# A change to a kernel

A Trainium2 kernel in raw Bass. Each change is traced through the code before it is run; then its result is given, and at the end why.

## The inputs

From the reference program:

~~~python
D_MODEL = 1024
BATCH = 1
SEQ = 256
DEPTH = 2
N_MIXERS = 2
N_A_LAYERS = (DEPTH + 1) // 2
N_B_LAYERS = DEPTH // 2
RMS_EPS = 1e-6
RWKV_HEAD = 64
RWKV_HEADS = D_MODEL // RWKV_HEAD
LORA_DECAY = 64
LORA_AAA = 64
LORA_GATE = 160
RWKV_GN_EPS = 64e-5
N_SHIFT = 6
RET_HEADS = 4
RET_QK = D_MODEL // RET_HEADS
RET_V = 2 * RET_QK
RET_CHUNK = 128
ROPE_BASE = 10000.0
D_FF = 2816
N_EXPERTS = 8
TOP_K = 2
D_FF_EXPERT = 3584
kernel_name = "hybrid_rwkv7_retnet_moe"
_drawn_inputs = setup_inputs
def setup_inputs(seed: int = 0) -> dict:
    key = jax.random.key(seed)
    ks = iter(jax.random.split(key, 48))
    D = D_MODEL
    NA, NB = N_A_LAYERS, N_B_LAYERS
    H, N = RWKV_HEADS, RWKV_HEAD
    def nrm(shape, scale):
        return jax.random.normal(next(ks), shape, jnp.float32) * scale
    def uni(shape, lo, hi):
        return jax.random.uniform(next(ks), shape, jnp.float32, lo, hi)
    inp = {}
    inp["x"] = nrm((BATCH, SEQ, D), 1.0)
    inp["norm_mix"] = 1.0 + nrm((DEPTH, D), 0.02)
    inp["norm_ffn"] = 1.0 + nrm((DEPTH, D), 0.02)
    inp["norm_final"] = 1.0 + nrm((D,), 0.02)
    inp["a_mu"] = uni((NA, N_SHIFT, D), 0.0, 1.0)
    inp["a_wr"] = nrm((NA, D, D), D ** -0.5)
    inp["a_wk"] = nrm((NA, D, D), D ** -0.5)
    inp["a_wv"] = nrm((NA, D, D), D ** -0.5)
    inp["a_wo"] = nrm((NA, D, D), D ** -0.5)
    inp["a_w0"] = uni((NA, D), -6.0, 1.0)
    inp["a_w1"] = nrm((NA, D, LORA_DECAY), D ** -0.5)
    inp["a_w2"] = nrm((NA, LORA_DECAY, D), 0.1 * LORA_DECAY ** -0.5)
    inp["a_a0"] = nrm((NA, D), 0.1)
    inp["a_a1"] = nrm((NA, D, LORA_AAA), D ** -0.5)
    inp["a_a2"] = nrm((NA, LORA_AAA, D), 0.1 * LORA_AAA ** -0.5)
    inp["a_g1"] = nrm((NA, D, LORA_GATE), D ** -0.5)
    inp["a_g2"] = nrm((NA, LORA_GATE, D), LORA_GATE ** -0.5)
    inp["a_kk"] = 0.85 + nrm((NA, D), 0.05)
    inp["a_ka"] = 1.0 + nrm((NA, D), 0.05)
    inp["a_rk"] = nrm((NA, H, N), 0.1)
    inp["a_gn_w"] = 1.0 + nrm((NA, D), 0.02)
    inp["a_gn_b"] = nrm((NA, D), 0.02)
    inp["b_wq"] = nrm((NB, D, RET_HEADS * RET_QK), D ** -0.5)
    inp["b_wk"] = nrm((NB, D, RET_HEADS * RET_QK), D ** -0.5)
    inp["b_wv"] = nrm((NB, D, RET_HEADS * RET_V), D ** -0.5)
    inp["b_wg"] = nrm((NB, D, RET_HEADS * RET_V), D ** -0.5)
    inp["b_wo"] = nrm((NB, RET_HEADS * RET_V, D), (RET_HEADS * RET_V) ** -0.5)
    inp["f_w1"] = nrm((NA, D, D_FF), D ** -0.5)
    inp["f_w3"] = nrm((NA, D, D_FF), D ** -0.5)
    inp["f_w2"] = nrm((NA, D_FF, D), D_FF ** -0.5)
    inp["m_router"] = nrm((NB, D, N_EXPERTS), D ** -0.5)
    inp["m_w1"] = nrm((NB, N_EXPERTS, D, D_FF_EXPERT), D ** -0.5)
    inp["m_w3"] = nrm((NB, N_EXPERTS, D, D_FF_EXPERT), D ** -0.5)
    inp["m_w2"] = nrm((NB, N_EXPERTS, D_FF_EXPERT, D), D_FF_EXPERT ** -0.5)
    return inp
def setup_inputs(seed=0):
    import zlib
    import numpy as np
    out = dict(_drawn_inputs(seed))
    spreads = {}
    factors = {'norm_final': 2.992, 'a_w1': 4.64, 'a_w2': 4.962}
    for name, (base, spread) in spreads.items():
        noise = np.random.default_rng([zlib.crc32(name.encode()), seed]).standard_normal(out[name].shape)
        drawn = base * np.exp(spread * noise) if base else spread * noise
        out[name] = __import__('jax').numpy.asarray(drawn.astype(out[name].dtype))
    for name, factor in factors.items():
        out[name] = (out[name] * factor).astype(out[name].dtype)
    return out
~~~

## The kernel

This version passes the check below. Parts that the changes do not touch are left out, as marked.

~~~python
import math
from contextlib import ExitStack
import numpy as np
import concourse.bass as bass
from concourse import mybir
F32 = mybir.dt.float32
F32R = mybir.dt.float32r
I32 = mybir.dt.int32
ALU = mybir.AluOpType
ACT = mybir.ActivationFunctionType
AX = mybir.AxisListType
P = 128
D = 1024
T = 256
KT = D // P
TT = T // P
EPS = 1e-6
GN_EPS = 64e-5
NH, HN = 16, 64
NP = NH // 2
CH = 64
NC = T // CH
LEVELS = 6
# ... lines 24 to 29 left out
SLOT = 4096
R_UNIT = 1024
R_RING = 8
R_UNITS = 3 * KT
UNIT = 2048
RING = 6
# ... lines 36 to 56 left out
Q_COLS = Q_LEV + (LEVELS - 1) * 64
def const_tables():
# ... lines 59 to 75 left out
    for lv in range(LEVELS):
        b = 2 << lv
        same = (r // b) == (k // b)
        low = same & (r % b >= b // 2) & (k % b < b // 2)
        up = same & (k % b >= b // 2) & (r % b < b // 2)
        if lv == 0:
            q[:, Q_LOW0:Q_LOW0 + 64], q[:, Q_UP0:Q_UP0 + 64] = low, up
        else:
            q[:, Q_LEV + 64 * (lv - 1):Q_LEV + 64 * lv] = low | (r == k)
# ... lines 85 to 97 left out
def build(nc, x, consts, qconsts, tabs, params, rows, rstream, pstream, mstream, out):
    ctx = ExitStack()
    with ctx:
        def sb(name, cols, dt=F32):
            return ctx.enter_context(nc.sbuf_tensor(name, [P, cols], dt))
# ... lines 103 to 111 stand in the diff
        workr = sb("workr", WORK, F32R)
        h = sb("h", TT * D)
        cst = sb("cst", C_COLS)
        par = sb("par", P_COLS)
        small = sb("small", 256)
        route = sb("route", 384)
        itab = sb("itab", 16, I32)
        sent = nc.dram_tensor("sent", ((NI + 1) * P, D), F32, kind="Internal").ap()
# ... lines 120 to 128 stand in the diff
        def pair(i):
            n = i % (M_PAIRS if i >= PRE else PAIRS)
            base, at = (pairs_r, n * 2 * UNIT) if n < PAIRS else (workr, 12288 + (n - PAIRS) * 2 * UNIT)
            return base[:, at:at + UNIT], base[:, at + UNIT:at + 2 * UNIT]
        def vec(v, k):
            return par[:, v * KT + k:v * KT + k + 1]
# ... lines 135 to 150 stand in the diff
        BKh = blk(8, 2).rearrange("p (n c k) -> p n c k", n=NP, c=NC)
        UV = blk(12, 2).rearrange("p (c h v) -> p c h v", c=NC, h=NH)
        gtok = blk(14).rearrange("p (t d) -> p t d", t=TT)
        vtok_r = blk(15).rearrange("p (t d) -> p t d", t=TT)
        AR = blk(16, 2).rearrange("p (n c x t) -> p n c x t", n=NP, c=NC, x=2)
        ygT = fm(blk(16))
        Qm = [blk(n).rearrange("p (h t) -> p h t", h=NH) for n in (4, 5, 8, 9)]
        def place(hd):
            return 8 * (hd // 8) + 4 * (hd % 2) + (hd // 2) % 4
        sets = []
        for n in (6, 10):
            whole = blk(n, 2)
            part = [whole[:, i * 1024:(i + 1) * 1024] for i in range(4)]
# ... lines 164 to 176 stand in the diff
        lora2, gate2a, gate2b = (lora_sb[:, 768 + n * D:768 + (n + 1) * D] for n in range(3))
        wo2 = blk(6, 2)
        gC = small[:, 64:96]
        bon = small[:, 96:128].rearrange("p (t h) -> p t h", t=TT)
# ... lines 181 to 187 left out
        def wk(a, n, dims="", base=work, **sizes):
            v = base[:, a:a + n]
            return v.rearrange(f"p ({dims}) -> p {dims}", **sizes) if dims else v
        sq0 = blk(8).rearrange("p (t d) -> p t d", t=TT)
        xn_ = wk(0, 2048, "t d", t=TT)
        uT2 = [None] + [wk(a, 4096, "k x t", workr, k=KT, x=2) for a in (17408, 2048)]
# ... lines 194 to 225 left out
        yh, yl = (wk(a, 1024, base=workr) for a in (20480, 21504))
        hot = wk(11264, 256, "t s", t=TT)
        hot1 = wk(11520, 256, "t s", t=TT)
        hotT = wk(11776, 256, base=workr)
        fetched = [xn_[:, 0, :], xn_[:, 1, :], wk(7168, 1024), wk(10240, 1024)]
        hg = wk(22528, 1024)
        actTh, actTl = (wk(a, 1024, "b g s", workr, b=2, g=4) for a in (8192, 9216))
# ... lines 233 to 245 left out
        s_gr = sem("gain_row_stored")
        s_gm = sem("gained_residual_ready")
        s_rr = sem("routing_root_ready")
        s_dg = sem("root_diagonals_ready")
# ... lines 250 to 255 stand in the diff
        s_wo = [sem(f"rwkv_output_weights_{c}") for c in range(2)]
        s_wf = sem("rwkv_output_weights_used")
        s_u = sem("normed_tile_ready")
        s_dx = sem("token_difference_ready")
        s_pad = sem("normed_pad_zeroed")
        s_mx = [sem(f"mix_{n}_tile_ready") for n in "rwkvag"]
# ... lines 262 to 266 left out
        s_w = [sem(f"weights_{i}") for i in range(RING)]
# ... lines 268 to 280 left out
        s_pj = sem("projection_ready")
        s_pe = sem("projection_stored")
        s_kkr = sem("kk_raw_ready")
        s_sq = sem("kk_squared")
        s_pz = sem("pool_zeroed")
        s_g = sem("cumulated_decay_ready")
# ... lines 287 to 348 left out
        s_w3 = sem("moe_w3_product_ready")
        s_m1 = sem("moe_silu_ready")
        s_ma = sem("moe_act_ready")
        s_ye = sem("expert_output_stored")
        s_fin = sem("final_ready")
# ... lines 354 to 360 stand in the diff
                5: [("B", 0, 0), ("B", 1, 0), ("B", 2, 0), ("B", 3, 0), ("Q", 0, 1)]}
        for lv in range(1, LEVELS):
            jobs += [("W", 0, lv)] + fill[lv] + [("T", 0, lv)] * (lv < LEVELS - 1) + [("R", 0, lv)]
        jobs += [("Q", 1, 0)]
        jobs += [("W", 1, 1), ("Q", 1, 1), ("T", 1, 1), ("X", 0, 0), ("R", 1, 1),
# ... lines 366 to 375 left out
        before = {j: next((i for i in reversed(jobs[:n]) if slot_of[i] == slot_of[j]), None) for n, j in enumerate(jobs)}
        stores = {"V": "a", "B": "a", "T": "a", "R": "a", "Y": "a", "M": "d", "N": "d", "Z": "d", "Q": "d", "W": "d", "S": "d",
                  "X": "ad", "U": "ad", "G": "ad"}
        count = {}
        for who in "ad":
            mine = [j for j in jobs if who in stores[j[0]] and j[0] != "G"]
            count.update({(j, who): n + 1 for n, j in enumerate(mine)})
# ... lines 383 to 388 left out
        def jbank(job, half=None):
# ... lines 390 to 426 left out
        def _(sp):
            for t in range(TT):
                sp.dma_start(hv[:, t, :], x[:, t, :]).then_inc(s_x[t], 16)
            for i in range(R_UNITS):
# ... lines 431 to 440 left out
                elif n == KT - 1:
                    sp.wait_ge(s_pj, J_K + 4)
                elif KT <= n < 2 * KT - 1:
                    sp.wait_ge(s_rt, n - KT + 1)
                elif n == 2 * KT - 1:
                    sp.wait_ge(s_pj, J_RB + 2)
                k, w = i % KT, (2, 4, 6)[i // KT]
                sp.dma_start(r_unit(i).rearrange("p (c n) -> p c n", c=2),
                             rstream[w:w + 2, :, k * 512:(k + 1) * 512].rearrange("c p n -> p c n")
                             ).then_inc(s_ra[i % R_RING], 16)
# ... lines 451 to 457 left out
            for i in (0, 1, 4, 5, 2, 3):
                if i == 2:
                    sp.wait_ge(s_acc, 3)
                sp.dma_start(unit(i), pstream[i]).then_inc(s_w[i % RING], 16)
            peeled = (PRE - RING) % RING
            for i in range(RING, RING + peeled):
                sp.wait_ge(s_lo, i - RING + 1)
                sp.dma_start(unit(i), pstream[i]).then_inc(s_w[i % RING], 16)
            with sp.Fori(0, (PRE - RING - peeled) // RING) as g:
                for j in range(RING):
                    i = RING + peeled + j
                    sp.wait_ge(s_lo, g * RING + (i - RING + 1))
                    sp.dma_start(unit(i), pstream[bass.ds(g * RING + i, 1), :, :].rearrange(
                        "a p n -> p (a n)")).then_inc(s_w[i % RING], 16)
            with sp.Fori(0, NE * E_UNITS // RING) as g:
                for j in range(RING):
                    i = PRE + j
                    sp.wait_ge(s_lo, g * RING + (i - RING + 1))
                    sp.dma_start(unit(i), mstream[bass.ds(g * RING + j, 1), :, :].rearrange(
                        "a p n -> p (a n)")).then_inc(s_w[i % RING], 16)
            sp.wait_ge(s_tabr, 1)
            extras = sp.value_load(itab[0:1, 0:1], min_val=0, max_val=EXTRA)
            for n in range(EXTRA):
                with sp.If(extras > n):
                    e = sp.value_load(itab[0:1, n + 1:n + 2], min_val=0, max_val=NE - 1)
                    base = PRE + (NE + n) * E_UNITS
                    with sp.Fori(0, E_UNITS // RING) as g:
                        for j in range(RING):
                            i = base + j
                            sp.wait_ge(s_lo, g * RING + (i - RING + 1))
                            sp.dma_start(unit(i), mstream[bass.ds(e * E_UNITS + g * RING + j, 1), :, :]
                                         .rearrange("a p n -> p (a n)")).then_inc(s_w[i % RING], 16)
# ... lines 490 to 499 left out
        def _(pool):
            chain = [0]
            def link(ins):
                chain[0] += 1
                ins.then_inc(p_step, 1)
                pool.wait_ge(p_step, chain[0])
# ... lines 506 to 515 stand in the diff
                                    gC.rearrange("p (n c) -> p n c", c=NC)[:, :, 0:NC - 1].unsqueeze(3).to_broadcast(
                                        [P, NP, NC - 1, P]), ALU.mult).then_inc(s_BKh, 1)
            pool.wait_ge(s_pz, 1)
            for c in range(NC):
                if c % 2 == 0:
# ... lines 521 to 523 left out
                if c == 2:
# ... lines 525 to 527 left out
                    seeds, eye = sets[1]["seeds"], qc[:, Q_EYE:Q_EYE + 64]
# ... lines 529 to 531 left out
                nc.gpsimd.tensor_copy(UV[r0:r0 + 64, c], vtok_r[r0:r0 + 64, c // 2, :].rearrange(
                    "p (h v) -> p h v", h=NH)).then_inc(s_uv, 1)
# ... lines 534 to 537 left out
            v4 = vtok_r.rearrange("p t (h v) -> p (t h) v", h=NH)
# ... lines 539 to 542 left out
            nc.gpsimd.tensor_tensor(gtok, gtok, gnw.unsqueeze(1).to_broadcast([P, TT, D]), ALU.mult).then_inc(s_cb, 1)
# ... lines 544 to 546 left out
            nc.gpsimd.tensor_tensor(y0, y0, gsum.unsqueeze(2).to_broadcast([P, NH, HN]), ALU.subtract).then_inc(s_gc0, 1)
# ... lines 548 to 579 left out
        def _(a):
# ... lines 581 to 584 left out
            def norm_squares():
# ... lines 586 to 589 left out
                act_f(sd[:, 0:2], rstd[:, 0:2], ACT.Sqrt).then_inc(s_sd, 1)
# ... lines 591 to 595 left out
            def root(n):
                a.wait_ge(s_ms, n + 1)
                act_f(sd[:, 2 * n:2 * n + 2], rstd[:, 2 * n:2 * n + 2], ACT.Sqrt).then_inc(s_sd, 1)
            def norm_high(n, v, c):
                a.wait_ge(s_nt, turns_for(n, c))
                for k in range(4 * c, 4 * c + 4):
                    act_f(uT2[n][:, k, 0, :], turned(n, k), ACT.Copy, scale=vec(v, k)).then_inc(s_uTa, 1)
            def split(i):
                a.wait_ge(s_w[i % RING], 16 * (i // RING + 1))
                if i >= PAIRS:
                    a.wait_ge(s_pu, i - PAIRS + 1)
                act_f(pair(i)[0], unit(i), ACT.Copy).then_inc(s_hi, 1)
            norm_squares()
            a.dma_start(cst[:, C_TRI:], consts[:, C_TRI:]).then_inc(s_rc, 16)
            a.dma_start(qc, qconsts).then_inc(s_q, 16)
            a.dma_start(gnw, rows[0:1, :].to_broadcast([P, D])).then_inc(s_q, 16)
            a.dma_start(gnb, rows[1:2, :].to_broadcast([P, D])).then_inc(s_q, 16)
            def take(j):
                a.wait_ge(s_pj, j + 1)
                return ps[:, j % 8, :]
            def store(j, dst, q, function=ACT.Copy):
# ... lines 617 to 634 stand in the diff
                for j, dst, v in ((J_WA + 2 * q, dT, V_W0), (J_WA + 2 * q + 1, aT, V_A0)):
                    b = take(j)
                    for i in range(2):
                        k = 2 * q + i
                        ins = act_f(fm(dst)[:, k, :], b[:, i * T:(i + 1) * T], ACT.Sigmoid, bias=vec(v, k))
                    ins.then_inc(s_pe, 1)
            a.wait_ge(s_g, 1)
            act_f(giT, gT, ACT.Exp, scale=math.exp(-0.5)).then_inc(s_gi, 1)
            a.wait_ge(s_gi, 1)
            act_f(gT, gT, ACT.Exp, scale=-math.exp(-0.5)).then_inc(s_ge, 1)
            for q in range(2):
                store(J_RB + q, rT, 2 + q)
            for q in range(4):
                b = take(J_G + q)
                act_f(gtok[:, q % 2, (q // 2) * 512:(q // 2 + 1) * 512], b, ACT.Copy).then_inc(s_pe, 1)
            for j in jobs:
                kind, c, n = j
                up = 64 * (1 - c % 2)
                if "a" in stores[kind]:
                    a.wait_ge(*made(j))
                    if kind == "V":
                        act_f(vtok_r[:, c // 4, c % 4 * T:(c % 4 + 1) * T], jbank(j, 0)[:, 0:T], ACT.Copy).then_inc(s_ja, 1)
                    elif kind == "B":
                        act_f(BKT[:, 2 * c:2 * c + 2, 0:NC - 1, :].rearrange("p n c k -> p n (c k)"),
                              jbank(j).rearrange("p (n s) -> p n s", n=2)[:, :, 0:(NC - 1) * P], ACT.Copy).then_inc(s_ja, 1)
                    elif kind in "TR":
                        act_f(sets[c][kind].rearrange("p c n s -> p (c n s)"), jbank(j), ACT.Copy).then_inc(s_ja, 1)
                    elif kind == "X":
                        act_f(Xst[0:64].rearrange("p n v -> p (n v)"), jbank(j, 0)[0:64, :], ACT.Copy).then_inc(s_ja, 1)
                    elif kind == "U":
                        act_f(UV[up:up + 64, c, 0::2, :], jbank(j, 0)[up:up + 64, :].rearrange("p (n v) -> p n v", n=NP),
                              ACT.Copy).then_inc(s_ja, 1)
                    elif kind == "Y":
                        act_f(yS[:, c].rearrange("p (n x) v -> p x n v", x=2),
                              jbank(j).rearrange("p (x n v) -> p x n v", x=2, n=NP), ACT.Copy).then_inc(s_ja, 1)
                    elif kind == "G":
                        act_f(ygT[:, 0:4, c * P:(c + 1) * P], jbank(j, 0).rearrange("p (k s) -> p k s", k=4),
                              ACT.Copy).then_inc(s_ygT, 1)
# ... lines 673 to 677 left out
                if number[j] == gn_root_after or j == ("Y", 1, 0):
                    a.wait_ge(s_gv, 1 if number[j] == gn_root_after else 2)
                    act_f(gsd, gvar, ACT.Sqrt).then_inc(s_gs, 1)
# ... lines 681 to 690 left out
            def ffn_high(f):
                a.wait_ge(s_fa, f + 1)
                act_f(hTh[:, f, :], a32[:, f % 2, :], ACT.Copy).then_inc(s_fah, 1)
            a.wait_ge(s_nil, 1)
            for f in range(FT):
# ... lines 696 to 698 left out
                act_f(low2[:, f % 2], hidden_banks(f)[:, :, T:2 * T], ACT.Copy).then_inc(s_fc, 1)
# ... lines 700 to 727 left out
            def o_deviation(t):
                a.wait_ge(s_om, t + 1)
                act_f(rsd[:, 4 * t:4 * t + 4], rss[:, 4 * t:4 * t + 4], ACT.Sqrt).then_inc(s_or, 1)
            for j in rjobs:
                kind, i, who = j
                bank = ps[:, rnum[j[:2]] % 8, :]
                if kind == "o":
# ... lines 735 to 739 left out
                    act_f(osq, bank, ACT.Square, accum_out=rss[:, i:i + 1]).then_inc(s_oss, 1)
                    if i == 3:
                        o_deviation(0)
                elif kind in "vg":
# ... lines 744 to 749 left out
                    act_f(dst[:, i % 2, (i // 2) * 512:(i // 2 + 1) * 512], bank,
                          ACT.Copy if kind == "v" else ACT.Silu, scale=sd[:, 4 + i % 2:5 + i % 2]).then_inc(s_rA, 1)
                elif kind == "t":
                    t, kg = i // 4, i % 4
                    a.wait_ge(s_rj, rnum[j[:2]] + 1)
                    act_f(ogTh[:, 4 * kg:4 * kg + 4, t * P:(t + 1) * P], bank.rearrange("p (k s) -> p k s", k=4),
                          ACT.Copy).then_inc(s_rA, 1)
# ... lines 757 to 760 left out
            def split_first(i):
                a.wait_ge(s_w[i % RING], 16 * (i // RING + 1))
                act_f(pair(i)[0], unit(i), ACT.Copy).then_inc(s_hi, 1)
            def routing_gain(c):
                a.wait_ge(s_nt, turns_for(3, c))
                for k in (4 * c, 4 * c + 1):
                    act_f(uT3[:, k, :], turned(3, k), ACT.Copy, scale=vec(V_NF1, k)).then_inc(s_uTa, 1)
            a.wait_ge(s_gn, 1)
            act_f(grow.rearrange("p (b n) -> p b n", b=2), ps[:, 2:4, :], ACT.Copy).then_inc(s_gr, 1)
# ... lines 770 to 780 left out
            for t in range(TT):
                act_f(xn_[:, t, :], xn_[:, t, :], ACT.Copy, scale=sd[:, 6 + t:7 + t]).then_inc(s_xn, 1)
# ... lines 783 to 785 left out
            def gathered_high(before):
                for g in range(2):
                    a.wait_ge(s_xg, before + g + 1)
                    act_f(xeTh[:, 4 * g:4 * g + 4, :], ps[:, 2 + g, :].rearrange("p (k s) -> p k s", k=4),
                          ACT.Copy).then_inc(s_xh, 1)
            def store_output(items):
# ... lines 792 to 794 left out
                act_f(ysb[:, 512:1024], ps[:, 5, :], ACT.Copy).then_inc(s_ye, 1)
# ... lines 796 to 799 left out
            def item(e, last, first=False):
                def split_e(lo, hi):
                    for n in range(lo, hi):
                        i = PRE + n
                        a.wait_ge(s_w[i % RING], e * (16 * E_UNITS // RING) + 16 * (i // RING + 1))
                        a.wait_ge(s_pu, e * E_UNITS + (i - M_PAIRS + 1))
                        act_f(pair(i)[0], unit(i), ACT.Copy).then_inc(s_hi, 1)
                def act_high(i):
                    a.wait_ge(s_gp, e * FJ + (i + 1))
                    act_f(actTh[:, i % 2], ps[:, 6 + i % 2, :].rearrange("p (g s) -> p g s", g=4),
                          ACT.Copy).then_inc(s_ga, 1)
# ... lines 811 to 847 left out
            for c in range(2):
                a.wait_ge(s_lo6, c + 1)
                act_f(yh[:, c * 512:(c + 1) * 512], ps[:, 4 + c, :], ACT.Copy).then_inc(s_yh, 1)
# ... lines 851 to 857 left out
            act_f(sd[:, 8:10], rstd[:, 8:10], ACT.Sqrt).then_inc(s_sd, 1)
            a.wait_ge(s_hg, 1)
            a.wait_ge(s_fr5, 1)
            act_f(xn_[:, 0, :], hg, ACT.Copy, scale=sd[:, 8:9]).then_inc(s_fin0, 1)
        @block.vector
        def _(v):
# ... lines 864 to 874 left out
            def norm_low(n, vn, c):
                for k in range(4 * c, 4 * c + 4):
                    v.wait_ge(s_uTa, 8 * (n - 1) + 2 * (k // 2) + 2)
                    V.scalar_tensor_tensor(out=uT2[n][:, k, 1, :], in0=turned(n, k), scalar=vec(vn, k),
                                           in1=uT2[n][:, k, 0, :].bitcast(F32), op0=ALU.mult,
                                           op1=ALU.subtract).then_inc(s_uTd, 1)
# ... lines 881 to 900 left out
            def split(i):
                v.wait_ge(s_hi, i + 1)
                V.tensor_tensor(pair(i)[1], unit(i), pair(i)[0].bitcast(F32), ALU.subtract).then_inc(s_lo, 1)
# ... lines 904 to 911 left out
            def normed(k):
                if k % 2 == 0:
                    v.wait_ge(s_nt, k // 2 + 1)
                V.scalar_tensor_tensor(out=uP[:, k, 1:T + 1], in0=ps[:, 4 + k // 2, (k % 2) * T:(k % 2 + 1) * T],
                                       scalar=vec(V_NM0, k), in1=rrow0, op0=ALU.mult, op1=ALU.mult).then_inc(s_u, 1)
            def difference(k):
                v.wait_ge(s_u, k + 1)
                V.tensor_tensor(dxT[:, k, :], uP[:, k, 0:T], uP[:, k, 1:T + 1], ALU.subtract).then_inc(s_dx, 1)
            def mixed(n, k):
                v.wait_ge(s_dx, k + 1)
                V.scalar_tensor_tensor(out=mix[n][:, k, :], in0=dxT[:, k, :], scalar=vec(V_MU + n, k),
                                       in1=uP[:, k, 1:T + 1], op0=ALU.mult, op1=ALU.add).then_inc(s_mx[n], 1)
# ... lines 924 to 929 left out
                mixed(MA, k)
            for n in (MG, MR, MV):
                for k in range(KT):
                    mixed(n, k)
            v.wait_ge(s_pe, J_K + 4)
# ... lines 935 to 941 stand in the diff
            v.wait_ge(s_pe, J_WA + 7)
# ... lines 943 to 948 stand in the diff
            link(V.scalar_tensor_tensor(out=kmT, in0=kmT, scalar=1.0, in1=kT, op0=ALU.add, op1=ALU.mult))
            link(V.tensor_tensor(aT, kkT, aT, ALU.mult))
            c4 = lambda z: z.rearrange("p (n c t) -> p n c t", n=NP, c=NC)
            v.wait_ge(s_gi, 1)
            for o in range(2):
                for pos, src in ((o, kmT), (1 - o, aT)):
                    V.tensor_tensor(BK[:, :, o::2, pos, :], c4(src)[:, :, o::2, :], c4(giT)[:, :, o::2, :],
# ... lines 956 to 959 left out
            V.tensor_copy(gC.unsqueeze(2), gT.rearrange("p (c t) -> p c t", t=CH)[:, :, CH - 1:CH])
            v.wait_ge(s_pe, J_G + 4)
            V.scalar_tensor_tensor(out=A3[:, :, 0, 1:CH], in0=c3(kkT)[:, :, 1:CH], scalar=-1.0,
                                   in1=c3(gT)[:, :, 0:CH - 1], op0=ALU.mult, op1=ALU.mult).then_inc(s_AR, 1)
            V.tensor_scalar(A3[:, :, 0, 0:1], c3(kkT)[:, :, 0:1], -1.0, None, ALU.mult).then_inc(s_AR, 1)
            v.wait_ge(s_pe, J_RB + 2)
            V.tensor_tensor(A3[:, :, 1, :], c3(rT), c3(gT), ALU.mult).then_inc(s_AR, 1)
            def bonus():
                v.wait_ge(s_AR, 3)
                for k in range(KT):
                    ins = V.scalar_tensor_tensor(out=fm(rT)[:, k, :], in0=fm(rT)[:, k, :], scalar=vec(V_RK, k),
                                                 in1=fm(kmT)[:, k, :], op0=ALU.mult, op1=ALU.mult)
# ... lines 972 to 1017 left out
            for j in jobs:
# ... lines 1019 to 1027 left out
                elif kind in "MN":
# ... lines 1029 to 1031 left out
                    else:
                        V.tensor_tensor(s["Rf"], b3, wide(Q_UP0, 16), ALU.mult)
                        V.tensor_tensor(s["Mf"], b3, wide(Q_MU, 16), ALU.mult).then_inc(s_jd, 1)
                        if c == 0:
                            v.wait_ge(s_jd, count[j, "d"])
# ... lines 1037 to 1041 left out
                elif kind == "X":
                    V.tensor_copy(Xst[64:128].rearrange("p n v -> p (n v)"), jbank(j, 1)[64:128, :]).then_inc(s_jd, 1)
                elif kind == "U":
                    up = 64 * (1 - c % 2)
                    V.tensor_copy(UV[up:up + 64, c, 1::2, :],
                                  jbank(j, 1)[up:up + 64, :].rearrange("p (n v) -> p n v", n=NP)).then_inc(s_jd, 1)
                elif kind == "S":
# ... lines 1049 to 1052 left out
                    else:
# ... lines 1054 to 1056 left out
                        V.tensor_tensor(new, St[3], b3, ALU.add).then_inc(s_jd, 1)
# ... lines 1058 to 1077 left out
            def ffn_low(f):
                v.wait_ge(s_fah, f + 1)
                V.tensor_tensor(hTl[:, f, :], a32[:, f % 2, :], hTh[:, f, :].bitcast(F32),
                                ALU.subtract).then_inc(s_fal, 1)
# ... lines 1082 to 1115 left out
            for j in rjobs:
# ... lines 1117 to 1119 left out
                bank = ps[:, rnum[j[:2]] % 8, :]
# ... lines 1121 to 1153 left out
            def gated_low(i):
# ... lines 1155 to 1157 left out
                V.tensor_tensor(ogTl[:, 4 * kg:4 * kg + 4, to],
                                ps[:, rnum["t", i] % 8, :].rearrange("p (k s) -> p k s", k=4),
                                ogTh[:, 4 * kg:4 * kg + 4, to].bitcast(F32), ALU.subtract).then_inc(s_rd, 1)
# ... lines 1161 to 1200 left out
            def gathered_low(n):
                g = n % 2
                v.wait_ge(s_xh, n + 1)
                V.tensor_tensor(xeTl[:, 4 * g:4 * g + 4, :], ps[:, 2 + g, :].rearrange("p (k s) -> p k s", k=4),
                                xeTh[:, 4 * g:4 * g + 4, :].bitcast(F32), ALU.subtract).then_inc(s_xl, 1)
# ... lines 1206 to 1228 left out
            V.tensor_tensor(rw(44, 2), rw(42, 2), rw(40, 2), ALU.subtract).then_inc(s_dt, 1)
# ... lines 1230 to 1297 left out
            def item(e, last, first=False):
                def split_e(lo, hi):
                    for n in range(lo, hi):
                        i = PRE + n
                        v.wait_ge(s_hi, e * E_UNITS + (i + 1))
                        V.tensor_tensor(pair(i)[1], unit(i), pair(i)[0].bitcast(F32), ALU.subtract).then_inc(s_lo, 1)
                def act_low(i):
                    v.wait_ge(s_ga, e * FJ + (i + 1))
                    V.tensor_tensor(actTl[:, i % 2], ps[:, 6 + i % 2, :].rearrange("p (g s) -> p g s", g=4),
                                    actTh[:, i % 2].bitcast(F32), ALU.subtract).then_inc(s_gd, 1)
# ... lines 1308 to 1340 left out
                else:
# ... lines 1342 to 1344 left out
                    for g in range(2):
                        v.wait_ge(s_xh, e * 2 + (3 + g))
                        V.tensor_tensor(xeTl[:, 4 * g:4 * g + 4, :], ps[:, 2 + g, :].rearrange("p (k s) -> p k s", k=4),
                                        xeTh[:, 4 * g:4 * g + 4, :].bitcast(F32), ALU.subtract).then_inc(s_xl, 1)
# ... lines 1349 to 1356 left out
            for c in range(2):
                cs = slice(c * 512, (c + 1) * 512)
                v.wait_ge(s_yh, c + 1)
                V.tensor_tensor(yl[:, cs], ps[:, 4 + c, :], yh[:, cs].bitcast(F32), ALU.subtract).then_inc(s_ylo, 1)
# ... lines 1361 to 1381 left out
        def _(pe):
            owed = []
            def M(*args, **kw):
                ins = nc.tensor.matmul(*args, **kw)
                if owed:
                    ins.then_inc(owed.pop(), 1)
                return ins
# ... lines 1389 to 1414 left out
            def M3(dst, left, right, start, stop, **kw):
                M(dst, left[0], right[0], start=start, stop=False, **kw)
                M(dst, left[0], right[1], start=False, stop=False, **kw)
                return M(dst, left[1], right[0], start=False, stop=stop, **kw)
            def parts(hl, *index):
                return tuple(z[(slice(None),) + index] for z in hl)
            pe.wait_ge(s_id, 16)
# ... lines 1422 to 1428 stand in the diff
                pe.wait_ge(s_ra[i % R_RING], 16 * (i // R_RING + 1))
                return r_unit(i)
            banks = [job(J_K + q) for q in range(4)]
            for k in range(KT):
                w = arrived(k)
                pe.wait_ge(s_mx[MK], k + 1)
                for f in range(KT):
                    ins = M(banks[f // 2][:, (f % 2) * T:(f % 2 + 1) * T], w[:, f * P:(f + 1) * P], mix[MK][:, k, :],
                            start=(k == 0 and f % 2 == 0), stop=(k == KT - 1), skip_group_check=True)
                    if k == KT - 1 and f % 2:
                        ins.then_inc(s_pj, 1)
# ... lines 1440 to 1444 left out
            b = job(J_T1)
            for k in range(KT):
                for m, n in enumerate((MW, MA)):
                    pe.wait_ge(s_mx[n], k + 1)
                    ins = M(b[64 * m:64 * m + 64, 0:T], l1[:, k, 64 * m:64 * m + 64], mix[n][:, k, :],
                            start=(k == 0), stop=(k == KT - 1))
            ins.then_inc(s_pj, 1)
            for m in range(2):
                b = job(J_G1 + m)
                for k in range(KT):
                    pe.wait_ge(s_mx[MG], k + 1)
                    ins = M(b[0:32 if m else P, 0:T], l1[:, k, 128 + P * m:256 + 32 * m], mix[MG][:, k, :], start=(k == 0),
                            stop=(k == KT - 1))
                ins.then_inc(s_pj, 1)
            pe.wait_ge(s_sq, 1)
            pe.wait_ge(s_q, 48)
            for n in range(4):
                M(job(J_SS + n), qc[:, Q_BO:Q_BO + P], sqT[:, n * 512:(n + 1) * 512], start=True,
# ... lines 1463 to 1475 stand in the diff
                        ins.then_inc(s_rt, 1)
            receptance(0, J_RA)
            pe.wait_ge(s_l2, 16)
            pe.wait_ge(s_pe, J_T1 + 1)
            for q in range(4):
                pair_of = [job(J_WA + 2 * q + m) for m in range(2)]
                for i in range(2):
                    k = 2 * q + i
                    for m in range(2):
                        r = slice(64 * m, 64 * m + 64)
                        ins = M(pair_of[m][:, i * T:(i + 1) * T], lora2[r, k * P:(k + 1) * P], lor[r, :], start=True, stop=True)
                        if i:
# ... lines 1488 to 1494 stand in the diff
                M(banks[q], sg1[:, t * P:(t + 1) * P], gate2a[:, n * 512:(n + 1) * 512], start=True, stop=False)
            for q in range(4):
                t, n, r = q % 2, q // 2, slice(32 * q, 32 * q + 32)
                M(banks[q], sg2[r, t * P:(t + 1) * P], gate2b[r, n * 512:(n + 1) * 512], start=False,
                  stop=True).then_inc(s_pj, 1)
# ... lines 1500 to 1516 left out
            rows_of = lambda hd: slice(64 * (hd % 2), 64 * (hd % 2) + 64)
# ... lines 1518 to 1536 left out
            for j in jobs:
# ... lines 1538 to 1544 left out
                if number[j] < 4:
                    pe.wait_ge(s_pe, (J_WA + 8, J_RB + 2, J_G + 3, J_G + 4)[number[j]])
                if kind != "Y":
                    slot_free(j)
                if kind == "V":
                    t, m = c // 4, c % 4
                    for k in range(KT):
                        w = arrived(2 * R_RING + k)
                        pe.wait_ge(s_mx[MV], k + 1)
# ... lines 1554 to 1627 left out
                elif kind == "Y":
# ... lines 1629 to 1631 left out
                    for hd in range(NH):
                        p_ = hd // 2
                        for i in range(2):
                            o = slice(64 * i, 64 * i + 64)
                            ins = M(jbank(j, hd % 2)[o, p_ * 64:(p_ + 1) * 64], Qm[2 * c + i][:, place(hd), 64:128],
                                    UV[:, 2 * c + i, hd, :], start=(p_ == 0 and c == 0 and i == 0), stop=True,
                                    skip_group_check=True)
# ... lines 1639 to 1654 left out
            for f in range(FT):
# ... lines 1656 to 1661 left out
                for i, k in order:
# ... lines 1663 to 1668 left out
                    bank = hidden_banks(f)[:, i, :]
                    M(bank, w[0][:, k, i, :], uT2[1][:, k, :, :].rearrange("p x t -> p (x t)"), start=(k == 0),
                      stop=False, skip_group_check=True)
                    ins = M(bank[:, 0:T], w[1][:, k, i, :], uT2[1][:, k, 0, :], start=False, stop=(k == KT - 1),
                            skip_group_check=True)
# ... lines 1674 to 1698 left out
            for j in rjobs:
# ... lines 1700 to 1703 left out
                bank = ps[:, n % 8, :]
# ... lines 1705 to 1814 left out
            def router(t, c):
                for k in range(4 * c, 4 * c + 4):
                    ins = M(ps[:, 3, 8 * t:8 * t + 8], uT3[:, k, t * P:(t + 1) * P],
                            par[:, P_ROUTER + 8 * k:P_ROUTER + 8 * k + 8], start=(k == 0 and t == 0), stop=(k == KT - 1),
                            skip_group_check=True)
# ... lines 1820 to 1838 left out
            M(ps[:, 7, 40:48], ones, m0, start=False, stop=True, skip_group_check=True).then_inc(s_cum, 1)
# ... lines 1840 to 1852 left out
            def item(e, last, first=False):
# ... lines 1854 to 1856 left out
                def hidden(j, i, done):
                    for half in range(2):
                        if first and j == 0 and i == 0:
                            pe.wait_ge(s_xl, half + 1)
# ... lines 1861 to 1941 left out
            for c in range(2):
# ... lines 1943 to 1950 left out
                for _, t, bank in mine:
                    M(ps[:, bank, :], hotT[:, t * P:(t + 1) * P], yl[:, cs], start=False, stop=True).then_inc(s_last, 1)
def kernel(**inputs):
# ... lines 1954 to 1956 left out
    def cols(w, n=512):
# ... lines 1958 to 2001 left out
~~~

## The check

Each version is built for the chip and then run in the instruction-level simulator with its race detector on. The run must end, and the outputs must be finite and agree with the reference within bounds. A version can fail by a data race, a semaphore race, a deadlock, NaN or inf, wrong values, a read of memory that it has not written, or a refusal by the build. The simulator fills memory that was never written with NaN and refuses most reads of bytes that still belong to an earlier tile.

## Change 1, to the kernel above

~~~diff
--- before.py
+++ after.py
@@ -103,9 +103,11 @@
         def sem(name):
             return ctx.enter_context(nc.semaphore(name))
         PAIR_COLS, WORK = PAIRS * 2 * UNIT, 25088
-        with nc.sbuf_tensor("mem", [P, RING * UNIT + PAIR_COLS + WORK], F32) as mem:
+        with nc.sbuf_tensor("ring_r", [P, RING * UNIT], F32R) as ring_r:
             pass
         ring = sb("ring", RING * UNIT)
+        with nc.sbuf_tensor("pairs", [P, PAIR_COLS], F32) as pairs:
+            pass
         pairs_r = sb("pairs_r", PAIR_COLS, F32R)
         with nc.sbuf_tensor("work", [P, WORK], F32) as work:
             pass
@@ -120,9 +122,10 @@
         back = nc.dram_tensor("back", ((NI + 1) * P, D), F32, kind="Internal").ap()
         ps = ctx.enter_context(nc.psum_tensor("ps", [P, 8, 512], F32))
         def slot(p):
-            return mem[:, p * SLOT:(p + 1) * SLOT]
+            return ring[:, p * SLOT:(p + 1) * SLOT]
+        J_K, J_T1, J_G1, J_SS, J_RA, J_WA, J_RB, J_G, J_END = 0, 4, 5, 7, 11, 13, 21, 23, 27
         def r_unit(i):
-            return mem[:, i % R_RING * R_UNIT:(i % R_RING + 1) * R_UNIT]
+            return ring[:, i % R_RING * R_UNIT:(i % R_RING + 1) * R_UNIT]
         def unit(i):
             p = (i + FIRST) % RING
             return ring[:, p * UNIT:(p + 1) * UNIT]
@@ -135,16 +138,26 @@
         hv = h[:, :].rearrange("p (t d) -> p t d", t=TT)
         ident = cst[:, C_ID:C_ID + P]
         ones = cst[:, C_ONE:C_ONE + P]
+        def region(low, high, n, count):
+            assert n + count <= 6 or n >= 6
+            return low[:, n * 2048:(n + count) * 2048] if n < 6 else high[:, (n - 6) * 2048:(n + count - 6) * 2048]
         def blk(n, count=1):
-            return mem[:, 3 * SLOT + n * 2048:3 * SLOT + (n + count) * 2048]
+            return region(pairs, work, n, count)
+        def blk_r(n, count=1):
+            return region(pairs_r, workr, n, count)
         def fm(a):
             return a.rearrange("p (k t) -> p k t", k=KT)
-        uP = mem[:, 3 * SLOT:3 * SLOT + KT * (T + 1)].rearrange("p (k t) -> p k t", k=KT)
+        uP = pairs[:, 0:KT * (T + 1)].rearrange("p (k t) -> p k t", k=KT)
         dxT = fm(blk(8))
         MR, MW, MK, MV, MA, MG = range(6)
         mix = [fm(blk(n)) for n in (3, 13, 12, 2, 10, 11)]
         kT, rT, aT = blk(4), blk(5), blk(6)
-        dT, restart, gT, giT = blk(7), blk(13), blk(11), blk(7)
+        dT, restart, gT, giT = blk(7), blk(14), blk(11), blk(7)
+        STORED_T1, STORED_SS, STORED_G1 = J_T1 + 1, J_T1 + 5, J_T1 + 7
+        mixR_hi, mixR_lo = fm(blk_r(10)), fm(blk_r(0))
+        ring8, ring8_lo = (z[:, 0:R_RING * R_UNIT].rearrange("p (k n) -> p k n", k=KT) for z in (ring, ring_r))
+        def wR_hi(k):
+            return blk_r(6, 2)[:, k * 512:(k + 1) * 512]
         sqT, kkT, kmT = blk(8), blk(9), blk(10)
         BK = blk(0, 2).rearrange("p (n c x t) -> p n c x t", n=NP, c=NC, x=2)
         BKT = blk(2, 2).rearrange("p (n c k) -> p n c k", n=NP, c=NC)
@@ -164,13 +177,13 @@
             full = {k: z.rearrange("p (c n s) -> p c n s", c=2, n=NP) for k, z in zip("TRMW", part)}
             flat = {k + "f": z.rearrange("p (x s) -> p x s", s=64) for k, z in zip("TRMW", part)}
             sets.append(dict(full, **flat, seeds=whole[:, 0:3072].rearrange("p (x s) -> p x s", s=64)))
-        qc = mem[:, 2 * SLOT:2 * SLOT + Q_COLS]
-        gnw = mem[:, 2 * SLOT + 1280:2 * SLOT + 2304]
-        gnb = mem[:, 2 * SLOT + 2304:2 * SLOT + 3328]
-        Xst = mem[:, 2 * SLOT + 3328:2 * SLOT + 3840].rearrange("p (n v) -> p n v", n=NP)
+        qc = ring[:, 2 * SLOT:2 * SLOT + Q_COLS]
+        gnw = ring[:, 2 * SLOT + 1280:2 * SLOT + 2304]
+        gnb = ring[:, 2 * SLOT + 2304:2 * SLOT + 3328]
+        Xst = ring[:, 2 * SLOT + 3328:2 * SLOT + 3840].rearrange("p (n v) -> p n v", n=NP)
         assert Q_COLS <= 1280
-        yS = mem[:, SLOT:SLOT + 2048].rearrange("p (t h v) -> p t h v", t=TT, h=NH)
-        St = [mem[:, SLOT + 2048 + 512 * i:SLOT + 2560 + 512 * i].rearrange("p (n v) -> p n v", n=NP) for i in range(4)]
+        yS = ring[:, SLOT:SLOT + 2048].rearrange("p (t h v) -> p t h v", t=TT, h=NH)
+        St = [ring[:, SLOT + 2048 + 512 * i:SLOT + 2560 + 512 * i].rearrange("p (n v) -> p n v", n=NP) for i in range(4)]
         lora_sb = blk(16, 2)
         lor, sg1, sg2 = (lora_sb[:, n * T:(n + 1) * T] for n in range(3))
         lora1 = blk(14, 2)[:, 0:KT * 288]
@@ -250,6 +263,10 @@
         s_rb = sem("root_row_ready")
         s_fr = sem("ffn_hidden_scaled")
         s_ra = [sem(f"rwkv_weights_{i}") for i in range(R_RING)]
+        s_rh = sem("receptance_weight_high_parts_ready")
+        s_rl = sem("receptance_weight_low_parts_ready")
+        s_mrh = sem("receptance_mix_high_parts_ready")
+        s_mrl = sem("receptance_mix_low_parts_ready")
         s_l1 = sem("lora_first_loaded")
         s_l2 = sem("lora_second_loaded")
         s_l3 = sem("gate_second_loaded")
@@ -354,7 +371,6 @@
         s_fin0 = sem("first_final_tile_ready")
         s_fr5 = sem("final_reciprocal_root_ready")
         s_out = sem("output_written")
-        J_K, J_T1, J_G1, J_SS, J_RA, J_WA, J_RB, J_G, J_END = 0, 4, 5, 7, 11, 13, 21, 23, 27
         jobs = [("V", 0, 0), ("V", 1, 0), ("M", 0, 0), ("N", 0, 0), ("V", 2, 0), ("V", 3, 0)]
         fill = {1: [("V", 4, 0)], 2: [("M", 1, 0), ("V", 5, 0)], 3: [("N", 1, 0), ("V", 6, 0)],
                 4: [("V", 7, 0), ("Z", 0, 0), ("Q", 0, 0)],
@@ -506,10 +522,10 @@
             nc.gpsimd.memset(nil, 0.0).then_inc(s_nil, 1)
             nc.gpsimd.memset(uP[:, :, 0:1], 0.0).then_inc(s_pad, 1)
             pool.wait_ge(s_pj, J_T1 + 1)
+            nc.gpsimd.memset(blk(12, 2), 0.0).then_inc(s_pz, 1)
+            pool.wait_ge(s_pj, J_G1 + 2)
             link(nc.gpsimd.memset(restart, 1.0))
             nc.gpsimd.memset(restart.rearrange("p (c t) -> p c t", t=CH)[:, :, 0:1], 0.0).then_inc(s_rs, 1)
-            pool.wait_ge(s_g, 1)
-            nc.gpsimd.memset(blk(12, 2), 0.0).then_inc(s_pz, 1)
             pool.wait_ge(s_BK, 4)
             pool.wait_ge(s_AR, 2)
             nc.gpsimd.tensor_tensor(BKh[:, :, 0:NC - 1, :], BK.rearrange("p n c x t -> p n c (x t)")[:, :, 0:NC - 1, :],
@@ -617,18 +633,26 @@
                 act_f(dst[:, q * 512:(q + 1) * 512], take(j), function).then_inc(s_pe, 1)
             for q in range(4):
                 store(J_K + q, kT, q)
+            def receptance_high(k):
+                a.wait_ge(s_ra[k], 32)
+                act_f(wR_hi(k), r_unit(k)[:, 0:512], ACT.Copy).then_inc(s_rh, 1)
             b = take(J_T1)
             act_f(lor[0:64, :], b[0:64, 0:T], ACT.Tanh)
             act_f(lor[64:128, :], b[64:128, 0:T], ACT.Copy).then_inc(s_pe, 1)
+            a.wait_ge(s_mx[MR], KT)
+            act_f(mixR_hi, mix[MR], ACT.Copy).then_inc(s_mrh, 1)
             a.wait_ge(s_kkr, 1)
             act_f(sqT, kkT, ACT.Square).then_inc(s_sq, 1)
+            for k in range(KT):
+                receptance_high(k)
+            a.preload_act_table(ACT.Sqrt)
+            for q in range(4):
+                store(J_SS + q, sqT, q, ACT.Sqrt)
             act_f(sg1, take(J_G1)[:, 0:T], ACT.Sigmoid).then_inc(s_pe, 1)
             b = take(J_G1 + 1)
             for r in range(4):
                 ins = act_f(sg2[32 * r:32 * r + 32, :], b[0:32, 0:T], ACT.Sigmoid)
             ins.then_inc(s_pe, 1)
-            for q in range(4):
-                store(J_SS + q, sqT, q, ACT.Sqrt)
             for q in range(2):
                 store(J_RA + q, rT, q)
             for q in range(4):
@@ -935,7 +959,14 @@
             for k in range(KT):
                 ins = V.tensor_scalar(fm(kkT)[:, k, :], fm(kT)[:, k, :], vec(V_KK, k), None, ALU.mult)
             ins.then_inc(s_kkr, 1)
-            v.wait_ge(s_pe, J_SS + 4)
+            v.wait_ge(s_mx[MV], KT)
+            v.wait_ge(s_mrh, 1)
+            V.tensor_tensor(mixR_lo, mix[MR], mixR_hi.bitcast(F32), ALU.subtract).then_inc(s_mrl, 1)
+            for k in range(KT):
+                v.wait_ge(s_rh, k + 1)
+                V.tensor_tensor(ring8_lo[:, k, 0:512], ring8[:, k, 0:512], wR_hi(k).bitcast(F32),
+                                ALU.subtract).then_inc(s_rl, 1)
+            v.wait_ge(s_pe, STORED_SS)
             link(V.tensor_scalar(sqT, sqT, 1e-12, None, ALU.max))
             link(V.reciprocal(sqT, sqT))
             link(V.tensor_tensor(kkT, kkT, sqT, ALU.mult))
@@ -943,6 +974,7 @@
             v.wait_ge(s_rs, 1)
             V.tensor_tensor_scan(gT, restart, dT, 0.0, ALU.mult, ALU.add).then_inc(s_g, 1)
             v.wait_ge(s_pe, J_WA + 8)
+            v.wait_ge(s_pj, J_RA + 2)
             for k in range(KT):
                 ins = V.tensor_scalar(fm(kmT)[:, k, :], fm(aT)[:, k, :], 1.0, vec(V_KA, k), ALU.subtract, ALU.mult)
             link(ins)
@@ -1422,7 +1454,9 @@
             transposes_x()
             root_row(0)
             def job(j):
-                if j >= 8:
+                if j >= J_WA:
+                    pe.wait_ge(s_pe, max(j - 7, STORED_G1))
+                elif j >= 8:
                     pe.wait_ge(s_pe, j - 7)
                 return ps[:, j % 8, :]
             def arrived(i):
@@ -1463,13 +1497,22 @@
                   stop=True).then_inc(s_pj, 1)
             def receptance(half, first):
                 banks = [job(first + i) for i in range(2)]
+                if not half:
+                    pe.wait_ge(s_mrl, 1)
                 for k in range(KT):
-                    w = arrived(R_RING + k)
-                    pe.wait_ge(s_mx[MR], k + 1)
+                    if half:
+                        w = arrived(R_RING + k)
+                    else:
+                        pe.wait_ge(s_rl, k + 1)
                     for i in range(4):
-                        f = 4 * half + i
-                        ins = M(banks[i // 2][:, (i % 2) * T:(i % 2 + 1) * T], w[:, f * P:(f + 1) * P], mix[MR][:, k, :],
-                                start=(k == 0 and i % 2 == 0), stop=(k == KT - 1), skip_group_check=True)
+                        bank, cols = banks[i // 2][:, (i % 2) * T:(i % 2 + 1) * T], slice(i * P, (i + 1) * P)
+                        start, stop = k == 0 and i % 2 == 0, k == KT - 1
+                        if half:
+                            ins = M(bank, w[:, 512:1024][:, cols], mix[MR][:, k, :], start=start, stop=stop,
+                                    skip_group_check=True)
+                        else:
+                            ins = M3(bank, (wR_hi(k)[:, cols], ring8_lo[:, k, cols]), (mixR_hi[:, k, :], mixR_lo[:, k, :]),
+                                     start=start, stop=stop, skip_group_check=True)
                         if k == KT - 1 and i % 2:
                             ins.then_inc(s_pj, 1)
                     if half and k < KT - 1:
@@ -1488,7 +1531,7 @@
                             ins.then_inc(s_pj, 1)
             receptance(1, J_RB)
             pe.wait_ge(s_l3, 32)
-            pe.wait_ge(s_pe, J_G1 + 2)
+            pe.wait_ge(s_pe, STORED_G1)
             banks = [job(J_G + q) for q in range(4)]
             for q in range(4):
                 t, n = q % 2, q // 2
~~~

### Trace

1. The hunks, in order.
 - `mem` is replaced by three alias pairs: `ring_r`/`ring`, `pairs`/`pairs_r`, `work`/`workr`.
 - `slot` and `r_unit` go through `ring`, and the `J_*` constants move up.
 - `blk` and the new `blk_r` go through `region`. `uP` is in `pairs`, and `restart` moves from blk 13 to blk 14.
 - New names: `STORED_*`, `mixR_hi` (blk 10), `mixR_lo` (blk 0), `ring8`, `ring8_lo`, `wR_hi` (blk 6 and 7).
 - `qc`, `gnw`, `gnb`, `Xst`, `yS`, `St` are renamed to `ring`.
 - Semaphores `s_rh`, `s_rl`, `s_mrh`, `s_mrl` are added.
 - Pool: `memset(blk(12, 2))` moves ahead of the `restart` memsets, which now wait for `J_G1 + 2`.
 - ACT: `mixR_hi` and `receptance_high` are added, a table preload is added, and the SS stores move before the G1 stores.
 - DVE: low parts are added, then waits `STORED_SS` and `J_RA + 2`.
 - PE: `job` waits change, half 0 of `receptance` uses `M3`, and the gate wait becomes `STORED_G1`.

2. Addresses. RING*UNIT = 12288 = 3*SLOT, so old `blk(n)` began at column n*2048 after the ring. `region` splits at n = 6, so `pairs` must be 12288 columns, PAIRS = 3. The constant is not printed, but `pair` places n ≥ PAIRS at `workr` 12288 and the split follows that layout. blk(16,2) ends at (18-6)*2048 = 24576 ≤ 25088. `uP` takes 8*257 = 2056 columns. Each alias is closed by `pass` immediately before its equal-sized twin is allocated, as `work`/`workr` is, and no size grows. Printed calls with count 2 start at 0, 2, 6, 8, 10, 12, 14, 16, so the assert holds for them.

3. Is the ring data intact for half 0? Receptance units i = 8..15 land in slot k with `s_ra[k]` = 32. ACT waits `a.wait_ge(s_ra[k], 32)` and copies columns 0:512 to `wR_hi(k)`. DVE waits `s_rh` k+1 and writes `ring8_lo[:, k, 0:512]` over its own `in0`, element for element at the same address. PE waits `s_rl` k+1. For k = 0, 3, 7 the counts are 1, 4, 8, and each engine makes eight increments. Half 1 reads only `w[:, 512:1024]`, which nobody overwrote, after its own `arrived(R_RING + k)`.

4. Can a value unit overwrite slot k early? SP waits `s_rt` ≥ k+1 for i = 16+k, and `s_rt` is incremented only under `if half`. The Trainium skill (tensor engine) says matmuls start and complete in program order, so all of half 0 is finished by then. Unit 23 waits `s_pj` ≥ J_RB+2. `s_ra[k]` therefore cannot reach 48 before ACT's wait for 32 has been met, since `s_rt` lies behind `s_rl` and `s_rh`.

5. `wR_hi` occupies blk 6 and 7, the homes of `aT` and `dT`. ACT writes those only after `take(J_WA + ...)`, where `s_pj` ≥ 14, and half 0 finishes at `s_pj` = 13. Earlier tenants: ACT writes `wR_hi` after `s_kkr`, which follows all mixing on DVE. Any earlier user in left-out lines is not visible.

6. `mixR_hi` is blk 10, which is also mix[MA]. Is MA still being read? ACT first passes `take(J_T1)`, so `s_pj` ≥ 5, after every MA matmul. It then waits `s_mx[MR]` ≥ 8 before reading blk 3. The next tenant is `kmT`, written by DVE after `s_pe` ≥ 21 and `s_pj` ≥ 13, so PE has finished reading `mixR_hi`.

7. `mixR_lo` is blk 0, over `uP`. The last readers of `uP` are the MV mixes; `v.wait_ge(s_mx[MV], KT)` waits for completion of the last one, and VectorE is strict FIFO. `s_mrh` orders the read of `mixR_hi`. `BK` overwrites blk 0 later on DVE, behind the `s_pj` ≥ 13 wait. PE waits `s_mrl` once, ahead of half 0, which also covers half 1's reads of mix[MR] after the removed `s_mx[MR]` waits: DVE wrote MR before ACT's `s_mrh`.

8. Pool. blk 12 is mix[MK] and blk 13 is mix[MW]. `s_pj` ≥ 5 follows both K and T1, so the early memset touches finished data. `restart` in blk 14 overlaps `lora1` (blk 14,15; 2304 columns), whose last reader is G1+1 at `s_pj` = 7, and `J_G1 + 2` = 7. Does `gtok`, also blk 14, overwrite `restart` before the scan reads it? ACT waits `s_g` before its J_G stores, and `s_g` is the scan's completion. `UV` copies still wait `s_pz`; with `restart` gone from blk 13, the old reason for waiting on `s_g` is gone too. The ones memset is linked before the zeros memset. DVE's `gT` in blk 11 (old MG) is behind `s_rs`, hence `s_pj` ≥ 7.

9. `s_pe` counts on ACT: K 1..4, T1 5, SS 6..9, G1 10 and 11, RA 12 and 13, WA 14..21. `STORED_SS` = 4+5 = 9 and `STORED_G1` = 11, both right. Bank reuse by `job(j)`:
 - j = 8, 9, 10, 11 wait for 1..4 (banks 0..3, K).
 - j = 12 waits 5 (bank 4, T1 stored at 5).
 - j = 13 and 14 wait 11 (banks 5 and 6, G1).
 - j = 15..18 wait 11 (SS stored by 9).
 - j = 19 waits 12, j = 20 waits 13 (RA), and j = 21 waits 14 (WA).
 From 13 on, stored count equals job index plus one, so `J_WA + 7`, `J_WA + 8`, `J_RB + 2` and `J_G + 4` keep their meaning.

10. Cycle? PE order is K, T1, G1, SS, RA. ACT after T1 needs `s_mx[MR]`, `s_kkr` and the DMAs; DVE for those needs only K stores. Unit 15 needs `s_pj` ≥ 4; the waits for units 8..14 are in left-out lines but unchanged. ACT's `receptance_high` needs nothing from SS. PE's SS needs `s_sq`, issued before it, then SS banks need `s_pe` ≤ 3. DVE produces `s_rl` before waiting for `STORED_SS`. ACT's wait for G1 is for a job PE ran earlier. RA's result is stored after G1; WA needs 11 for j = 13..18, reachable without RA, and 12 and 13 for j = 19 and 20, which are the stores of RA, a job PE ran earlier. No cycle appears.

11. Operands of `M3`: `wR_hi` and `mixR_hi` are written under F32R names by ACT, `ring8_lo` and `mixR_lo` under F32R names by DVE, and DVE reads high parts through `bitcast(F32)`. Products are hi·hi, hi·lo, lo·hi, covering the fp32 value up to lo·lo. Half 1 stays all fp32.

12. PSUM flags: at k = 0, i = 0 sends `start` only in its first matmul and clears the bank. Columns 256:512 for i = 1 then have clear bits; its first matmul overwrites and its next two add. The Trainium skill (PSUM) states that rule. `s_pj` rises twice, at k = 7 with i = 1 and 3.

13. Sqrt stores into `sqT`: `take(J_SS + q)` follows PE's read of those columns. `sqT` shares blk 8 with `dxT`, whose last DVE reads precede `s_kkr`. `a.preload_act_table(ACT.Sqrt)` touches no data; no other call of it is printed, and the Trainium skill does not say what the builder accepts. The left-out lines could still use the name `mem`, which cannot be judged.

14. Forecast. No printed line gives a race, cycle or wrong count. The riskiest access is the in-place low part in `ring8_lo` with its high part in blk 6 and 7, closed by `v.wait_ge(s_rh, k + 1)`, `pe.wait_ge(s_rl, k + 1)` and the `s_rt` wait before refill. The remaining doubt is an unseen tenant of blk 6, 7 or 14, and the preload call. The version is expected to pass.

Verdict before the run: it passes the check (chance of passing: 82 in 100).

### Result

The version passed the check. It also gave the right result on a Trainium2 chip.

## Why change 1 passed

A near version failed with a data race:

~~~text
RaceCondition: Single-core race (core 0)
WRITE(pairs_r) without proper synchronization with prior op READ(pairs) which is DVE instruction #65, but this WRITE is only synchronized with DVE instructions through #64.
[cut]
~~~

From that version to this one:

~~~diff
--- before.py
+++ after.py
@@ -960,4 +960,5 @@
                 ins = V.tensor_scalar(fm(kkT)[:, k, :], fm(kT)[:, k, :], vec(V_KK, k), None, ALU.mult)
             ins.then_inc(s_kkr, 1)
+            v.wait_ge(s_mx[MV], KT)
             v.wait_ge(s_mrh, 1)
             V.tensor_tensor(mixR_lo, mix[MR], mixR_hi.bitcast(F32), ALU.subtract).then_inc(s_mrl, 1)
~~~

The tightest place is the write of `mixR_lo`. `mixR_lo` is `fm(blk_r(0))`, columns 0 to 2047 of `pairs_r`. These bytes lie inside `uP`, which is columns 0 to 2055 of `pairs`. The last readers of `uP` are the MV mixes, because `mixed` takes `in1=uP[:, k, 1:T + 1]` and MV ends the loop `for n in (MG, MR, MV)`.

`v.wait_ge(s_mrh, 1)` does not cover them. ACT sends `s_mrh` after `a.wait_ge(s_mx[MR], KT)`, so it vouches for DVE work only through the last MR mix. The near version had just that wait. Its message says the write to `pairs_r` is ordered only through DVE #64, while #65 reads `pairs`. Likely #64 is the last MR mix, #65 the first MV mix and the writer the `mixR_lo` subtract; the message names none of them.

`v.wait_ge(s_mx[MV], KT)` closes it. All eight MV mixes increment that semaphore, so 8 means each has finished. The rule comes from the message: the checker wants a wait even between two DVE instructions. The Trainium skill (VectorE) measures stale same-engine read-after-write but no write-after-read. What the near version does on the chip is not run.

The trace in hindsight. The forecast was right. Step 7 decided it: it places `mixR_lo` over `uP`, names the MV mixes as last readers and quotes `v.wait_ge(s_mx[MV], KT)`. Step 14 names `ring8_lo` as the riskiest access, whereas the near version broke at `mixR_lo`; step 7 does not say that `s_mrh` alone reaches only the MR mixes. PAIRS = 3 in step 2 was inferred. Steps 5 and 13 left open an unseen tenant of blk 6 or 7, the preload call and leftover uses of `mem`; the result settles these for this version.

To carry over. When a new buffer reuses bytes under another name, list the last readers of the old tenant, those on the writer's own engine included. Check that the semaphore waited on counts those readers, not an earlier group of the same loop.
